# A change to a kernel

A Trainium2 kernel in raw Bass. Each change is traced through the code before it is run; then its result is given, and at the end why.

## The inputs

From the reference program:

~~~python
D_MODEL = 1024
BATCH = 1
SEQ = 256
DEPTH = 2
N_META = 16
N_MIXERS = 2
D_FF = 2816
CONV_WIDTH = 3
GLA_HEADS = 4
GLA_DK = D_MODEL // 2
GLA_DV = D_MODEL
GLA_HEAD_K = GLA_DK // GLA_HEADS
GLA_HEAD_V = GLA_DV // GLA_HEADS
GLA_GATE_RANK = 16
GLA_GATE_NORMALIZER = 16.0
GLA_CHUNK = 64
DEEPNORM_ALPHA = (2.0 * DEPTH) ** 0.25
DEEPNORM_BETA = (8.0 * DEPTH) ** -0.25
LN_EPS = 1e-5
RMS_EPS = 1e-6
N_CONV_LAYERS = (DEPTH + 1) // 2
N_GLA_LAYERS = DEPTH // 2
kernel_name = "hybrid_shortconv_gla_macaron_deepnorm"
_drawn_inputs = setup_inputs
def setup_inputs(seed: int = 0) -> dict:
    key = jax.random.key(seed)
    ks = jax.random.split(key, 16)
    nrm = jax.random.normal
    D, F = D_MODEL, D_FF
    gla_in_width = 2 * GLA_DK + 2 * GLA_DV + GLA_GATE_RANK
    return {
        "x": nrm(ks[0], (BATCH, SEQ, D), jnp.float32),
        "meta_tokens": nrm(ks[1], (N_META, D), jnp.float32),
        "ln_gain": 1.0 + 0.02 * nrm(ks[2], (DEPTH, 3, D), jnp.float32),
        "ln_bias": 0.02 * nrm(ks[3], (DEPTH, 3, D), jnp.float32),
        "ffn_w_in": nrm(ks[4], (DEPTH, 2, D, 2 * F), jnp.float32) * D ** -0.5,
        "ffn_w_out": nrm(ks[5], (DEPTH, 2, F, D), jnp.float32) * (F ** -0.5 * DEEPNORM_BETA),
        "conv_w_in": nrm(ks[6], (N_CONV_LAYERS, D, 3 * D), jnp.float32) * D ** -0.5,
        "conv_w": nrm(ks[7], (N_CONV_LAYERS, CONV_WIDTH, D), jnp.float32) * CONV_WIDTH ** -0.5,
        "conv_w_out": nrm(ks[8], (N_CONV_LAYERS, D, D), jnp.float32) * (D ** -0.5 * DEEPNORM_BETA),
        "gla_w_in": nrm(ks[9], (N_GLA_LAYERS, D, gla_in_width), jnp.float32) * D ** -0.5,
        "gla_w_gate_up": nrm(ks[10], (N_GLA_LAYERS, GLA_GATE_RANK, GLA_DK), jnp.float32) * GLA_GATE_RANK ** -0.5,
        "gla_b_gate": 0.01 * nrm(ks[11], (N_GLA_LAYERS, GLA_DK), jnp.float32),
        "gla_norm_w": 1.0 + 0.02 * nrm(ks[12], (N_GLA_LAYERS, GLA_HEAD_V), jnp.float32),
        "gla_w_out": nrm(ks[13], (N_GLA_LAYERS, GLA_DV, D), jnp.float32) * (GLA_DV ** -0.5 * DEEPNORM_BETA),
    }
def setup_inputs(seed=0):
    import zlib
    import numpy as np
    out = dict(_drawn_inputs(seed))
    spreads = {}
    factors = {'gla_b_gate': 8.0, 'gla_norm_w': 8.0}
    for name, (base, spread) in spreads.items():
        noise = np.random.default_rng([zlib.crc32(name.encode()), seed]).standard_normal(out[name].shape)
        drawn = base * np.exp(spread * noise) if base else spread * noise
        out[name] = __import__('jax').numpy.asarray(drawn.astype(out[name].dtype))
    for name, factor in factors.items():
        out[name] = (out[name] * factor).astype(out[name].dtype)
    return out
~~~

## The kernel

This version passes the check below. Parts that the changes do not touch are left out, as marked.

~~~python
from contextlib import ExitStack
import concourse.bass as bass
from concourse import mybir
F32 = mybir.dt.float32
F32R = mybir.dt.float32r
ALU = mybir.AluOpType
ACT = mybir.ActivationFunctionType
P = 128
LN_EPS = 1e-5
RMS_EPS = 1e-6
RING = 6
KU = 8
WARM = (4, 4, 8)
def hybrid_trunk(nc, x, meta_tokens, ln_gain, ln_bias, ffn_w_in, ffn_w_out, conv_w_in, conv_w,
                 conv_w_out, gla_w_in, gla_w_gate_up, gla_b_gate, gla_norm_w, gla_w_out, out):
    _, SEQ, D = x.shape
    META = meta_tokens.shape[0]
    DEPTH = ln_gain.shape[0]
# ... lines 19 to 21 left out
    T = META + SEQ
    KD = D // P
# ... lines 24 to 30 left out
    ALPHA = (2.0 * DEPTH) ** 0.25
# ... lines 32 to 41 left out
    UNITS = at
    CONV_PARTS = (1, 2, 0)
    FFN_NORM = [0, 2, 3, 5]
    CONV_NORM, GLA_NORM = 1, 4
    LAST_NORM = 3 * DEPTH - 1
    ctx = ExitStack()
    with ctx:
# ... lines 49 to 57 left out
        resid = sb("resid", [P, KD, T])
# ... lines 59 to 61 left out
        meanD = sb("meanD", [P, P])
# ... lines 63 to 65 left out
        total = sb("total", [P, T])
        total_sq = sb("total_sq", [P, T])
        sq = sb("sq", [P, 2, T])
        mean = sb("mean", [P, T])
        mean_sq = sb("mean_sq", [P, T])
# ... lines 71 to 74 left out
        h_f = sb("h_f", [P, 3, T])
# ... lines 76 to 107 left out
        b_sb = h_f
# ... lines 109 to 125 left out
        bank = [ctx.enter_context(nc.psum_tensor(f"bank{i}", [P, 512], F32)) for i in range(8)]
        raw_landed = [sem(f"raw_landed{i}") for i in range(RING)]
        hi_split, lo_split, unit_used = sem("hi_split"), sem("lo_split"), sem("unit_used")
# ... lines 129 to 133 left out
        xhi_ready, xlo_ready, resid_ready = sem("xhi_ready"), sem("xlo_ready"), sem("resid_ready")
        silu_ready, prod_ready = sem("silu_ready"), sem("prod_ready")
        midhi_ready, mid_ready = sem("midhi_ready"), sem("mid_ready")
        z_ready, shift_meaned, shift_copied = sem("z_ready"), sem("shift_meaned"), sem("shift_copied")
        shifted, sq_ready, total_ready, totals_ready = sem("shifted"), sem("sq_ready"), sem("total_ready"), sem("totals_ready")
        stat_ready, mean_copied, meansq_ready = sem("stat_ready"), sem("mean_copied"), sem("meansq_ready")
        centred, var_ready, std_ready, rstd_ready = sem("centred"), sem("var_ready"), sem("std_ready"), sem("rstd_ready")
        scaled_ready, h_ready = sem("scaled_ready"), sem("h_ready")
# ... lines 142 to 145 left out
        cum_made, b_copied, diffs_ready = sem("cum_made"), sem("b_copied"), sem("diffs_ready")
# ... lines 147 to 160 left out
        def conv_col(tap, m):
            return consts[:, bass.ds((12 + tap) * KD + m, 1)]
        def norm_col(vt):
            return consts[:, (12 + TAPS) * KD + vt:(12 + TAPS) * KD + vt + 1]
        def tokens(n):
            return slice(T - n, T)
# ... lines 167 to 179 left out
        def _(sp):
# ... lines 181 to 188 left out
            def load_ffn(f, n0):
                w_in = columns(ffn_w_in[f // 2, f % 2])
                w_out = columns(ffn_w_out[f // 2, f % 2])
                def tile_pair(n, t, step=0):
                    load(n, w_in[:, :, bass.ds(t * P, P)], step)
                    load(n + 1, w_in[:, :, bass.ds(F + t * P, P)], step)
                for t in range(4):
                    tile_pair(n0 + 2 * t, t)
                with sp.Fori(0, (KF - 4) // SETS) as i:
                    for j in range(SETS):
                        tile_pair(n0 + 8 + 2 * j, i * SETS + (4 + j), i)
                with sp.Fori(0, KD // 2) as i:
                    for j in range(2):
                        for u, (k0, k1) in enumerate(K_PARTS):
                            load(n0 + FFN_IN + 3 * j + u, w_out[:, k0:k1, bass.ds(i * 2 * P + j * P, P)], i)
# ... lines 204 to 219 left out
                load(n + 1 + m, w[:, :, c0:c0 + P])
            w = columns(gla_w_out[0])
            for m in range(KD):
                load(n + GLA_TILES + m, w[:, :, m * P:(m + 1) * P])
            load_ffn(3, unit0["f3"])
            for part in range(4):
                sp.wait_ge(out_copied, part + 1)
                b, cols = part % 2, slice(part // 2 * D // 2, (part // 2 + 1) * D // 2)
                sp.dma_start(out[0, b * P:(b + 1) * P, cols], out_tok[:, b, cols]).then_inc(out_stored, 16)
            sp.wait_ge(out_stored, 16 * 4)
        @block.gpsimd
        def _(pool):
            row = 0
            for source in (ln_gain.rearrange("l s (k p) -> (l s k) p", p=P),
                           ln_bias.rearrange("l s (k p) -> (l s k) p", p=P),
                           conv_w.rearrange("l s (k p) -> (l s k) p", p=P),
                           gla_norm_w.rearrange("l (k p) -> (l k) p", p=P)):
                pool.dma_start(const_rows[row:row + source.shape[0], :], source).then_inc(rows_landed, 16)
                row += source.shape[0]
            pool.dma_start(gate_up[0:RANK, :], gla_w_gate_up[0]).then_inc(gate_landed, 16)
            pool.dma_start(gate_up[RANK:RANK + 1, :], gla_b_gate).then_inc(gate_landed, 16)
            nc.gpsimd.memset(ident[:], 0.0).then_inc(ident_zeroed, 1)
            nc.gpsimd.memset(cum[:], 1.0 / 16.0).then_inc(ident_zeroed, 1)
            nc.gpsimd.memset(pick[:], 0.0).then_inc(pick_zeroed, 1)
            pool.wait_ge(ident_zeroed, 1)
            nc.gpsimd.affine_select(out=ident[:], in_=ident[:], compare_op=ALU.not_equal, fill=1.0, base=0,
                                    pattern=[[-1, P]], channel_multiplier=1).then_inc(masks_set, 1)
            pool.wait_ge(ident_zeroed, 2)
            pool.wait_ge(masks_set, 1)
            nc.gpsimd.affine_select(out=cum[:], in_=cum[:], compare_op=ALU.is_ge, fill=0.0, base=0,
                                    pattern=[[1, P]], channel_multiplier=-1).then_inc(masks_set, 1)
            pool.wait_ge(masks_set, 2)
            nc.gpsimd.memset(cum[0:CH, CH:P], 0.0).then_inc(masks_set, 1)
            pool.wait_ge(pick_zeroed, 1)
            for h in range(HEADS):
                pool.wait_ge(masks_set, h + 3)
                first_row = pick[h * 32:(h + 1) * 32, :]
# ... lines 257 to 262 stand in the diff
                pool.wait_ge(scores_copied, h + 1)
                s = sT[:, h % 2, :].rearrange("p (b i) -> p b i", i=P)
                nc.gpsimd.affine_select(out=s, in_=s, compare_op=ALU.is_ge, fill=0.0, base=0,
# ... lines 266 to 271 stand in the diff
                if n >= RING:
                    act.wait_ge(unit_used, n + 1 - RING + step * RING)
                act.wait_ge(raw_landed[n % RING], (step + (n // RING + 1)) * 16)
                nc.scalar.activation(w_hi[:, n % RING, :], raw[:, n % RING, :], ACT.Copy).then_inc(hi_split, 1)
            def square_chunk(q, mo, n_tok, step=0):
                cols = tokens(n_tok)
                if mo == 0:
                    act.wait_ge(shifted, q + 1)
                    nc.scalar.activation(total_sq[:, cols], resid[:, 0, cols], ACT.Square).then_inc(sq_ready, 1)
                    return
                act.wait_ge(z_ready, step * 2 + (KD * q + mo + 1))
                if mo >= 2:
                    act.wait_ge(totals_ready, step * 2 + ((KD - 2) * q + mo - 1))
                elif q:
                    act.wait_ge(stat_ready, 2 * q)
                nc.scalar.activation(sq[:, mo % 2, cols], resid[:, bass.ds(step * 2 + mo, 1), cols],
                                     ACT.Square).then_inc(sq_ready, 1)
            def copy_out(part):
                act.wait_ge(out_turned, part + 1)
# ... lines 291 to 298 stand in the diff
                    act.wait_ge(scaled_ready, KD * q + k + 1)
                    if q == LAST_NORM:
                        nc.scalar.activation(resid[:, k, cols], scaled[:, k % 3, cols], ACT.Identity,
                                             bias=ln_bias_col(q, k)).then_inc(h_ready, 1)
                        if k == KD // 2 + 1:
                            copy_out(0)
                        continue
                    nc.scalar.activation(x_hi[:, k, cols], scaled[:, k % 3, cols], ACT.Identity,
# ... lines 307 to 321 stand in the diff
                    if mo == 1:
# ... lines 323 to 330 stand in the diff
                    chunk(0)
                    chunk(1)
                    with act.Fori(0, (KD - 4) // 2) as i:
                        chunk(2, i)
                        chunk(3, i)
                    chunk(KD - 2)
                    chunk(KD - 1)
                else:
                    for mo in range(KD):
                        chunk(mo)
            def ffn(f, n0, n_tok):
                cols = tokens(n_tok)
                def silu(t, step=0):
                    g = KF * f + t
                    act.wait_ge(unit_used, step * RING + (n0 + 2 * t + 1))
                    if g >= SETS:
                        act.wait_ge(mid_ready, step * SETS + (g - SETS + 1))
                    nc.scalar.activation(silu_g[:, t % SETS, cols], bank[2 * (t % SETS)][:, 0:n_tok],
                                         ACT.Silu).then_inc(silu_ready, 1)
                def tile(t, step=0):
                    n = n0 + 2 * t
                    split_hi(n + RING, step)
                    silu(t, step)
                    split_hi(n + 1 + RING, step)
                silu(0)
                split_hi(n0 + RING)
                silu(1)
                for u in range(1, 4):
                    split_hi(n0 + u + RING)
                for t in range(2, 2 + SETS):
                    tile(t)
                with act.Fori(0, (KF - 4) // SETS - 1) as i:
                    for t in range(2 + SETS, 2 + 2 * SETS):
                        tile(t, i)
                tile(KF - 2)
                tile(KF - 1)
                out_projection(FFN_NORM[f], n0 + FFN_IN, 3, n_tok)
# ... lines 368 to 371 left out
            split_hi(0)
            for k in range(KD):
                act.wait_ge(h0_ready, k + 1)
                nc.scalar.activation(x_hi[:, k, :], resid[:, k, :], ACT.Copy).then_inc(xhi_ready, 1)
                if k == 3:
                    split_hi(1)
            for n in range(2, RING):
                split_hi(n)
# ... lines 380 to 382 left out
            nc.scalar.mul(resid[:], resid[:], ALPHA).then_inc(alpha_applied, 1)
# ... lines 384 to 387 left out
            def copy_u(m, step=0):
                act.wait_ge(unit_used, step * RING + (n0 + 3 * m + 2))
# ... lines 390 to 392 left out
            def conv_chunk(m, step=0):
                n = n0 + 3 * m
                split_hi(n + RING, step)
                copy_u(m, step)
                split_hi(n + 1 + RING, step)
                split_hi(n + 2 + RING, step)
            conv_chunk(0)
            conv_chunk(1)
            with act.Fori(0, KD // 2 - 1) as i:
                conv_chunk(2, i)
                conv_chunk(3, i)
            out_projection(CONV_NORM, n0 + 3 * KD, 1, T)
            ffn(1, unit0["f1"], T)
            ffn(2, unit0["f2"], T)
            n0 = unit0["gla"]
            act.wait_ge(gz_ones, 1)
            def gla_tile(j):
                act.wait_ge(unit_used, n0 + j + 1)
                ps = bank[j if j < 4 else j % 2]
                if j == 0:
                    nc.scalar.activation(gzT[0:RANK, :], ps[0:RANK, 0:T], ACT.Copy).then_inc(gla_evac, 1)
                elif j <= HEADS:
                    nc.scalar.activation(kT[:, j - 1, :], ps[:, 0:T], ACT.Copy).then_inc(gla_evac, 1)
                elif j <= 2 * HEADS:
                    nc.scalar.mul(qT[:, j - 1 - HEADS, :], ps[:, 0:SEQ], float(P) ** -0.5).then_inc(gla_evac, 1)
                elif j <= 2 * HEADS + KD:
                    v = j - 1 - 2 * HEADS
                    if v >= 2:
                        act.wait_ge(v_turned, v - 1)
                    nc.scalar.activation(vT[:, v % 2, :], ps[:, 0:T], ACT.Copy).then_inc(gla_evac, 1)
                else:
                    m = j - 1 - 2 * HEADS - KD
                    if m == 0:
                        act.wait_ge(log_a_ready, 2)
                    nc.scalar.activation(silu_out[:, m, :], ps[:, 0:SEQ], ACT.Silu).then_inc(gla_evac, 1)
                split_hi(n0 + j + RING)
            def softplus(stage):
                areas = [(soft[0:META, 0, :], log_a[0:META, 0, :]), (soft[:, 1:, :], log_a[:, 1:, :])]
                if stage == 0:
                    act.wait_ge(logits_copied, BLOCKS)
                    for s, a in areas:
                        nc.scalar.activation(s, a, ACT.Abs).then_inc(soft_step, 1)
                    act.wait_ge(soft_step, 2)
                    for s, a in areas:
                        nc.scalar.activation(s, s, ACT.Exp, scale=-1.0).then_inc(soft_step, 1)
                else:
                    act.wait_ge(soft_step, 4)
                    for s, a in areas:
                        nc.scalar.activation(s, s, ACT.Ln, bias=1.0).then_inc(soft_step, 1)
            def copy_b(h):
                act.wait_ge(cum_made, h + 1)
                if h >= 3:
                    act.wait_ge(exps_ready, 5 * (h - 2))
                    act.wait_ge(diffs_ready, 3 * (h - 2))
                nc.scalar.activation(b_sb[:, h % 3, :], bank[6 + h % 2][:, 0:T], ACT.Copy).then_inc(b_copied, 1)
            def decays(h):
                act.wait_ge(diffs_ready, 3 * h + 3)
                if h >= 1:
                    act.wait_ge(decayed, 2 * h)
                nc.scalar.activation(e_last[:], d_last[:, h % 2, :], ACT.Exp, scale=-1.0).then_inc(exps_ready, 1)
                nc.scalar.activation(e_buf[:, 0, :], d_ref[:, h % 3, :], ACT.Exp).then_inc(exps_ready, 1)
                nc.scalar.activation(e_buf[:, 1, :], d_ref[:, h % 3, :], ACT.Exp, scale=-1.0).then_inc(exps_ready, 1)
                nc.scalar.activation(e_buf[:, 2, :], b_sb[:, h % 3, META:T], ACT.Exp).then_inc(exps_ready, 1)
                nc.scalar.activation(decay[:, h, :], b_sb[:, h % 3, META - 1:KT0:CH], ACT.Exp).then_inc(exps_ready, 1)
            def copy_v(v):
                h, vt = v // VT, v % VT
                act.wait_ge(v_turned, v + 1)
                if h >= 2:
                    act.wait_ge(o_made, h - 1)
                half = slice(vt * P, (vt + 1) * P)
                nc.scalar.activation(v_tok[0:META, h % 2, 0, half], bank[5][0:META, SEQ:SEQ + P], ACT.Copy)
                nc.scalar.activation(v_tok[:, h % 2, 1:, half],
                                     bank[5][:, 0:SEQ].rearrange("p (b n) -> p b n", n=P), ACT.Copy).then_inc(v_tok_ready, 1)
            def copy_o(h):
                act.wait_ge(o_made, h + 1)
                o = o_sb[:, VT * h:VT * h + VT, :]
                nc.scalar.activation(o, bank[3][:].rearrange("p (v t) -> p v t", v=VT), ACT.Copy).then_inc(o_copied, 1)
                act.wait_ge(o_copied, h + 1)
                if h >= 1:
                    act.wait_ge(ms_made, h)
                nc.scalar.activation(o_sq[:], o, ACT.Square).then_inc(o_squared, 1)
            def root_ms(part):
                heads = slice(0, 96) if part == 0 else slice(96, P)
                act.wait_ge(ms_made, 3 if part == 0 else 4)
                nc.scalar.activation(rms[heads, :], bank[2][heads, 0:SEQ], ACT.Sqrt,
                                     bias=eps[heads, 1:2]).then_inc(rms_root, 1)
            def round_y(m):
                act.wait_ge(y_step, m + 1)
                nc.scalar.activation(y_hi[:, m, :], y_t[:, m % 2, :], ACT.Copy).then_inc(yhi_ready, 1)
            for j in range(GLA_TILES):
                gla_tile(j)
# ... lines 484 to 494 left out
                if 10 <= j < 10 + KD:
                    copy_v(j - 10)
                if j in (13, 15, 17, 19):
                    copy_o((j - 13) // 2)
                if j in (18, 20):
                    root_ms((j - 18) // 2)
                m = j - 1 - 2 * HEADS - KD
                if j >= 21:
                    round_y(2 * (j - 21))
                    round_y(2 * (j - 21) + 1)
            out_projection(GLA_NORM, n0 + GLA_TILES, 1, SEQ)
            ffn(3, unit0["f3"], SEQ)
        @block.vector
        def _(dve):
            def split_lo(n, step=0):
                dve.wait_ge(hi_split, step * RING + (n + 1))
                s = n % RING
                nc.vector.tensor_tensor(w_lo[:, s, :], raw[:, s, :], w_hi[:, s, :].bitcast(F32),
                                        ALU.subtract).then_inc(lo_split, 1)
            def take_shift(q, mo, n_tok, step=0):
                r = resid[:, bass.ds(step * 2 + mo, 1), tokens(n_tok)]
                nc.vector.tensor_tensor(r, r, shift[:, tokens(n_tok)], ALU.subtract).then_inc(shift_off, 1)
            def z_chunk(q, mo, n_tok, step=0):
                cols = tokens(n_tok)
                scale = 0.5 if q in FFN_NORM else 1.0
                z = resid[:, bass.ds(step * 2 + mo, 1), cols]
                if mo == 0:
                    if q == 0:
                        dve.wait_ge(alpha_applied, 1)
                    else:
                        dve.wait_ge(resid_ready, KD * q)
                if mo == 1:
                    dve.wait_ge(shift_meaned, q + 1)
                    nc.vector.tensor_copy(shift[:, cols], bank[4][:, 0:n_tok]).then_inc(shift_copied, 1)
                    dve.wait_ge(shift_copied, q + 1)
                    nc.vector.tensor_tensor(resid[:, 0:1, cols], resid[:, 0:1, cols], shift[:, cols],
                                            ALU.subtract).then_inc(shifted, 1)
# ... lines 532 to 549 stand in the diff
                                            ALU.subtract).then_inc(centred, 1)
                def x_low(k):
# ... lines 552 to 564 stand in the diff
                nc.vector.reciprocal(rstd[:, cols], std[:, cols]).then_inc(rstd_ready, 1)
                dve.wait_ge(rstd_ready, q + 1)
                for k in range(KD):
                    dve.wait_ge(centred, KD * q + k + 1)
                    if k >= 3:
                        dve.wait_ge(h_ready, KD * q + k - 2)
                    nc.vector.scalar_tensor_tensor(out=scaled[:, k % 3, cols], in0=resid[:, k, cols],
                                                   scalar=ln_gain_col(q, k), in1=rstd[:, cols], op0=ALU.mult,
                                                   op1=ALU.mult).then_inc(scaled_ready, 1)
                    if k + 2 < KD:
# ... lines 575 to 592 stand in the diff
                    chunk(0)
                    chunk(1)
                    with dve.Fori(0, (KD - 4) // 2) as i:
                        chunk(2, i)
                        chunk(3, i)
                    chunk(KD - 2)
                    chunk(KD - 1)
                else:
                    for mo in range(KD):
                        chunk(mo)
            def ffn(f, n0, n_tok):
                cols = tokens(n_tok)
                def gate_times_up(t, step=0):
                    g = KF * f + t
                    s = t % SETS
                    dve.wait_ge(silu_ready, step * SETS + (g + 1))
                    dve.wait_ge(unit_used, step * RING + (n0 + 2 * t + 2))
                    nc.vector.tensor_tensor(prod[:, s, cols], bank[2 * s + 1][:, 0:n_tok], silu_g[:, s, cols],
                                            ALU.mult).then_inc(prod_ready, 1)
                    dve.wait_ge(prod_ready, step * SETS + (g + 1))
                    at_t = bass.ds(step * SETS + t, 1)
                    nc.vector.tensor_copy(mid_hi[:, at_t, cols], prod[:, s:s + 1, cols]).then_inc(midhi_ready, 1)
                    dve.wait_ge(midhi_ready, step * SETS + (g + 1))
                    nc.vector.tensor_tensor(mid_lo[:, at_t, cols], prod[:, s:s + 1, cols],
                                            mid_hi[:, at_t, cols].bitcast(F32), ALU.subtract).then_inc(mid_ready, 1)
                def tile(t, step=0):
                    n = n0 + 2 * t
                    split_lo(n + RING, step)
                    gate_times_up(t, step)
                    split_lo(n + 1 + RING, step)
                gate_times_up(0)
                split_lo(n0 + RING)
                gate_times_up(1)
                for u in range(1, 4):
                    split_lo(n0 + u + RING)
                with dve.Fori(0, (KF - 4) // SETS) as i:
                    for t in range(2, 2 + SETS):
# ... lines 630 to 634 left out
            nc.vector.memset(meanD[:], 1.0 / D)
# ... lines 636 to 639 left out
            def take_x(k):
                dve.wait_ge(x_turned, k + 1)
                nc.vector.tensor_copy(resid[:, k, :], bank[k][:, 0:T]).then_inc(h0_ready, 1)
            def first_x_low(k):
                dve.wait_ge(xhi_ready, k + 1)
                nc.vector.tensor_tensor(x_lo[:, k, :], resid[:, k, :], x_hi[:, k, :].bitcast(F32),
# ... lines 646 to 648 left out
            split_lo(0)
# ... lines 650 to 654 left out
            for n in range(1, RING):
                split_lo(n)
# ... lines 657 to 661 left out
            def convolve(m, step=0):
# ... lines 663 to 667 left out
                at_m = bass.ds(mm, 1)
                t0, t1 = conv_t[:, 0:1, :], conv_t[:, 1:2, :]
                nc.vector.tensor_tensor(cu[:, s, TAPS - 1:TAPS - 1 + T], c_ps, u_sb[:, s, :], ALU.mult).then_inc(conv_step, 1)
                dve.wait_ge(conv_step, step * 12 + (done + 1))
                nc.vector.tensor_scalar(t0, cu[:, s:s + 1, 0:T], conv_col(0, mm), None, ALU.mult).then_inc(conv_step, 1)
                dve.wait_ge(conv_step, step * 12 + (done + 2))
                nc.vector.scalar_tensor_tensor(out=t1, in0=cu[:, s:s + 1, 1:1 + T], scalar=conv_col(1, mm), in1=t0,
                                               op0=ALU.mult, op1=ALU.add).then_inc(conv_step, 1)
                dve.wait_ge(conv_step, step * 12 + (done + 3))
                nc.vector.scalar_tensor_tensor(out=t0, in0=cu[:, s:s + 1, 2:2 + T], scalar=conv_col(2, mm), in1=t1,
                                               op0=ALU.mult, op1=ALU.add).then_inc(conv_step, 1)
                split_lo(n0 + 3 * m + 1 + RING, step)
                dve.wait_ge(conv_step, step * 12 + (done + 4))
                dve.wait_ge(unit_used, step * RING + (n0 + 3 * m + 3))
                nc.vector.tensor_tensor(t1, b_ps, t0, ALU.mult).then_inc(conv_step, 1)
# ... lines 683 to 687 left out
            def conv_chunk(m, step=0):
                n = n0 + 3 * m
                split_lo(n + RING, step)
                convolve(m, step)
                split_lo(n + 2 + RING, step)
            conv_chunk(0)
            conv_chunk(1)
            with dve.Fori(0, KD // 2 - 1) as i:
# ... lines 696 to 725 left out
            def apply_decays(h):
# ... lines 727 to 730 left out
                nc.vector.tensor_tensor(k_st[:, h % 2, :], kT[:, h, 0:KT0], e_last[:], ALU.mult).then_inc(kst_ready, 1)
                dve.wait_ge(exps_ready, 5 * h + 4)
                dve.wait_ge(gla_evac, 1 + 2 * HEADS)
                nc.vector.tensor_tensor(q_pos[:, h, :], qT[:, h, :], e_buf[:, 0, :], ALU.mult).then_inc(decayed, 1)
                dve.wait_ge(kst_ready, h + 1)
                nc.vector.tensor_tensor(kT[:, h, META:T], kT[:, h, META:T], e_buf[:, 1, :], ALU.mult)
                dve.wait_ge(decayed, 2 * h + 1)
                nc.vector.tensor_tensor(qT[:, h, :], qT[:, h, :], e_buf[:, 2, :], ALU.mult).then_inc(decayed, 1)
# ... lines 739 to 749 left out
            def states(h):
# ... lines 751 to 754 left out
                for c in range(NC):
# ... lines 756 to 760 left out
                    nc.vector.scalar_tensor_tensor(out=state[:, c, :], in0=state[:, c - 1, :],
                                                   scalar=decay[:, h, c:c + 1], in1=ps, op0=ALU.mult,
                                                   op1=ALU.add).then_inc(state_ready, 1)
# ... lines 764 to 767 left out
            def scale_o(h):
                dve.wait_ge(rms_spread, h + 1)
                for vt in range(VT):
                    o = o_sb[:, VT * h + vt, :]
                    nc.vector.scalar_tensor_tensor(out=o, in0=o, scalar=norm_col(vt), in1=bank[6 + h % 2][:, 0:SEQ],
                                                   op0=ALU.mult, op1=ALU.mult).then_inc(o_scaled, 1)
            def gate_output(m):
# ... lines 775 to 778 left out
                nc.vector.tensor_tensor(y_t[:, m % 2, :], o_sb[:, m, :], silu_out[:, m, :], ALU.mult).then_inc(y_step, 1)
# ... lines 780 to 783 left out
            for j in range(GLA_TILES):
                split_lo(n0 + j + RING)
# ... lines 786 to 812 left out
            out_projection(GLA_NORM, n0 + GLA_TILES, 1, SEQ)
            ffn(3, unit0["f3"], SEQ)
        @block.tensor
        def _(pe):
            def block_of(w, n, k):
                return w[:, n % RING, k * P:(k + 1) * P]
            def multiply(ps, n, source, cols, k0=0, k1=KU, first=True, last=True, step=0, ready=None):
                hi, lo = source
                pe.wait_ge(lo_split, step * RING + (n + 1))
                for k in range(k0, k1):
                    if ready is not None:
                        pe.wait_ge(ready[0], ready[1] + k + 1)
                    w_h, w_l = block_of(w_hi, n, k - k0), block_of(w_lo, n, k - k0)
                    nc.tensor.matmul(ps, w_h, hi[:, k, cols], start=first and k == k0, stop=False)
                    nc.tensor.matmul(ps, w_h, lo[:, k, cols], start=False, stop=False)
                    mm = nc.tensor.matmul(ps, w_l, hi[:, k, cols], start=False, stop=last and k == k1 - 1)
                mm.then_inc(unit_used, 1)
            def multiply_together(outs, n0, q):
                cols = tokens(outs[0].shape[-1])
                gen = q + 1
                for u in range(len(outs)):
                    pe.wait_ge(lo_split, n0 + u + 1)
                keep_warm(n0, WARM[0])
                pe.wait_ge(var_ready, q + 1)
                keep_warm(n0, WARM[1])
                pe.wait_ge(std_ready, q + 1)
                keep_warm(n0, WARM[2])
                for k in range(KD):
                    pe.wait_ge(xhi_ready, KD * gen + k + 1)
                    for u, ps in enumerate(outs):
                        nc.tensor.matmul(ps, block_of(w_hi, n0 + u, k), x_hi[:, k, cols], start=k == 0, stop=False)
                        nc.tensor.matmul(ps, block_of(w_lo, n0 + u, k), x_hi[:, k, cols], start=False, stop=False)
                    pe.wait_ge(xlo_ready, KD * gen + k + 1)
                    for u, ps in enumerate(outs):
                        mm = nc.tensor.matmul(ps, block_of(w_hi, n0 + u, k), x_lo[:, k, cols], start=False,
                                              stop=k == KD - 1)
                        if k == KD - 1:
                            mm.then_inc(unit_used, 1)
            def keep_warm(n, count):
                for _ in range(count):
# ... lines 853 to 862 stand in the diff
                pe.wait_ge(sq_ready, KD * (q + 1))
                nc.tensor.matmul(bank[5][:, 0:n_tok], meanD[:], sq[:, (KD - 1) % 2, cols], start=False,
                                 stop=True).then_inc(stat_ready, 1)
            def out_projection(q, n0, k_parts, source, ready, n_tok):
                shift_in = 0 if source[0].shape[2] == T else T - n_tok
                src_cols = slice(tokens(n_tok).start - shift_in, T - shift_in)
                cols = tokens(n_tok)
                parts = len(k_parts)
                def mean_of_first():
# ... lines 872 to 877 stand in the diff
                        pe.wait_ge(z_ready, step * 2 + (KD * q + mo - 1))
# ... lines 879 to 888 stand in the diff
                    with pe.Fori(0, (KD - 4) // 2) as i:
                        chunk(2, i)
                        chunk(3, i)
                    chunk(KD - 2)
                    chunk(KD - 1)
                else:
                    for mo in range(KD):
                        chunk(mo)
                statistics(q, n_tok)
            def ffn(f, n0, n_tok, q):
                cols = tokens(n_tok)
                def tile(t, step=0, ready=None):
                    g = KF * f + t
                    if t >= SETS:
                        pe.wait_ge(mid_ready, step * SETS + (g - SETS + 1))
                    for half in range(2):
                        multiply(bank[2 * (t % SETS) + half][:, 0:n_tok], n0 + 2 * t + half, (x_hi, x_lo), cols,
                                 step=step, ready=ready if half == 0 else None)
                if q is None:
                    tile(0, ready=(xlo_ready, 0))
                    turn_constants()
                    tile(1)
                else:
                    multiply_together([bank[b][:, 0:n_tok] for b in range(4)], n0, q)
                if q is None:
                    pe.wait_ge(consts_ready, 1)
                tile(2)
                tile(3)
                tile(4)
                with pe.Fori(0, (KF - 4) // SETS - 1) as i:
                    for t in range(5, 5 + SETS):
                        tile(t, i)
                tile(KF - 2)
                tile(KF - 1)
                out_projection(FFN_NORM[f], n0 + FFN_IN, K_PARTS, (mid_hi, mid_lo), (mid_ready, KF * f), n_tok)
            def turn_constants():
                n_rows = consts.shape[1]
# ... lines 926 to 950 left out
            with pe.Fori(0, KD // 2 - 1) as i:
# ... lines 952 to 957 left out
            main = tokens(SEQ)
# ... lines 959 to 1070 left out
            out_projection(GLA_NORM, n0 + GLA_TILES, [(0, KU)], (y_hi, y_lo), (y_ready, 0), SEQ)
            ffn(3, unit0["f3"], SEQ, GLA_NORM)
            for k in range(KD):
                pe.wait_ge(h_ready, KD * LAST_NORM + k + 1)
                for b in range(SEQ // P):
                    mm = nc.tensor.transpose(bank[2 * (k // (KD // 2)) + b][:, (k % (KD // 2)) * P:(k % (KD // 2) + 1) * P],
                                             resid[:, k, META + b * P:META + (b + 1) * P], ident[:])
# ... lines 1078 to 1100 left out
~~~

## The check

Each version is built for the chip and then run in the instruction-level simulator with its race detector on. The run must end, and the outputs must be finite and agree with the reference within bounds. A version can fail by a data race, a semaphore race, a deadlock, NaN or inf, wrong values, a read of memory that it has not written, or a refusal by the build. The simulator fills memory that was never written with NaN and refuses most reads of bytes that still belong to an earlier tile.

## Change 1, to the kernel above

~~~diff
--- before.py
+++ after.py
@@ -257,6 +257,34 @@
                 nc.gpsimd.affine_select(out=first_row, in_=first_row, compare_op=ALU.not_equal, fill=1.0, base=0,
                                         pattern=[[0, P]], channel_multiplier=1).then_inc(masks_set, 1)
             pool.wait_ge(masks_set, 3 + HEADS)
+            def add_up(q, n_tok):
+                cols = tokens(n_tok)
+                def chunk(mo, step=0):
+                    pool.wait_ge(z_ready, step * 2 + (KD * q + mo + 1))
+                    if mo >= 2:
+                        pool.wait_ge(total_ready, step * 2 + ((KD - 2) * q + mo - 1))
+                    before = resid[:, 0:1, cols] if mo == 1 else total[:, cols]
+                    nc.gpsimd.tensor_tensor(total[:, cols], before, resid[:, bass.ds(step * 2 + mo, 1), cols],
+                                            ALU.add).then_inc(total_ready, 1)
+                    pool.wait_ge(sq_ready, step * 2 + (KD * q + mo + 1))
+                    if mo >= 2:
+                        pool.wait_ge(totals_ready, step * 2 + ((KD - 2) * q + mo - 1))
+                    nc.gpsimd.tensor_tensor(total_sq[:, cols], total_sq[:, cols], sq[:, mo % 2, cols],
+                                            ALU.add).then_inc(totals_ready, 1)
+                chunk(1)
+                with pool.Fori(0, (KD - 4) // 2) as i:
+                    chunk(2, i)
+                    chunk(3, i)
+                chunk(KD - 2)
+            def next_residual(q, n_tok):
+                cols = tokens(n_tok)
+                for k in range(KD):
+                    pool.wait_ge(h_ready, KD * q + k + 1)
+                    nc.gpsimd.tensor_scalar(resid[:, k, cols], h_f[:, k % 3, cols], ALPHA, None,
+                                            ALU.mult).then_inc(resid_ready, 1)
+            for q in range(GLA_NORM):
+                add_up(q, T)
+                next_residual(q, T)
             for h in range(HEADS):
                 if h:
                     pool.wait_ge(scores_masked, 2 * h)
@@ -266,6 +294,9 @@
                                         pattern=[[0, NC // 2], [1, P]], channel_multiplier=-1).then_inc(scores_masked, 1)
                 pool.wait_ge(scores_masked, 2 * h + 1)
                 nc.gpsimd.memset(s[0:CH, :, CH:P], 0.0).then_inc(scores_masked, 1)
+            add_up(GLA_NORM, SEQ)
+            next_residual(GLA_NORM, SEQ)
+            add_up(LAST_NORM, SEQ)
         @block.scalar
         def _(act):
             def split_hi(n, step=0):
@@ -291,8 +322,13 @@
                 for b in range(SEQ // P):
                     nc.scalar.activation(out_tok[:, b, part * D // 2:(part + 1) * D // 2], bank[2 * part + b][:],
                                          ACT.Copy).then_inc(out_copied, 1)
-            def normalise(q, n_tok):
+            def normalise(q, n_tok, late):
+                def split_hi_late(i):
+                    if i < len(late):
+                        split_hi(late[i] + RING)
                 cols = tokens(n_tok)
+                act.wait_ge(stat_ready, 2 * q + 1)
+                nc.scalar.activation(mean_sq[:, cols], bank[4][:, 0:n_tok], ACT.Square).then_inc(meansq_ready, 1)
                 act.wait_ge(var_ready, q + 1)
                 nc.scalar.activation(std[:, cols], var[:, cols], ACT.Sqrt, bias=eps[:, 0:1]).then_inc(std_ready, 1)
                 for k in range(KD):
@@ -307,15 +343,22 @@
                                          bias=ln_bias_col(q, k)).then_inc(xhi_ready, 1)
                     if k >= 3:
                         act.wait_ge(xlo_ready, KD * (q + 1) + k - 2)
+                        act.wait_ge(resid_ready, KD * q + k - 2)
                     nc.scalar.activation(h_f[:, k % 3, cols], scaled[:, k % 3, cols], ACT.Identity,
                                          bias=ln_bias_col(q, k)).then_inc(h_ready, 1)
-                    act.wait_ge(h_ready, KD * q + k + 1)
-                    nc.scalar.mul(resid[:, k, cols], h_f[:, k % 3, cols], ALPHA).then_inc(resid_ready, 1)
+                    if k in (3, 5):
+                        split_hi_late((k - 3) // 2)
                 if q == LAST_NORM:
                     copy_out(1)
             def out_projection(q, n0, parts, n_tok):
                 def chunk(mo, step=0):
                     n = n0 + parts * mo
+                    if mo == KD - 1:
+                        if parts == 3 and n + RING < UNITS:
+                            split_hi(n + RING)
+                        square_chunk(q, mo, n_tok)
+                        normalise(q, n_tok, range(n + parts // 2, n + parts) if q != LAST_NORM else ())
+                        return
                     for u in range(parts - 1):
                         if n + u + RING < UNITS:
                             split_hi(n + u + RING, step)
@@ -323,8 +366,6 @@
                         square_chunk(q, 0, n_tok)
                     if mo >= 1:
                         square_chunk(q, mo, n_tok, step)
-                    if mo == KD - 1:
-                        normalise(q, n_tok)
                     if n + parts - 1 + RING < UNITS:
                         split_hi(n + parts - 1 + RING, step)
                 if parts == 3:
@@ -532,18 +573,11 @@
                     take_shift(q, 1, n_tok)
                 if mo >= 1:
                     dve.wait_ge(shift_off, step * 2 + ((KD - 1) * q + mo))
-                if mo >= 2:
-                    dve.wait_ge(sq_ready, step * 2 + (KD * q + mo))
-                    nc.vector.tensor_tensor(total_sq[:, cols], total_sq[:, cols], sq[:, (mo - 1) % 2, cols],
-                                            ALU.add).then_inc(totals_ready, 1)
                 nc.vector.scalar_tensor_tensor(out=z, in0=bank[6 + mo % 2][:, 0:n_tok], scalar=scale, in1=z,
                                                op0=ALU.mult, op1=ALU.add).then_inc(z_ready, 1)
                 if 1 <= mo < KD - 1:
                     take_shift(q, mo + 1, n_tok, step)
-                    dve.wait_ge(z_ready, step * 2 + (KD * q + mo + 1))
-                    before = resid[:, 0:1, cols] if mo == 1 else total[:, cols]
-                    nc.vector.tensor_tensor(total[:, cols], before, z, ALU.add).then_inc(total_ready, 1)
-            def normalise(q, n_tok):
+            def normalise(q, n_tok, late):
                 cols = tokens(n_tok)
                 def centre(k):
                     nc.vector.tensor_tensor(resid[:, k, cols], resid[:, k, cols], mean[:, cols],
@@ -552,13 +586,11 @@
                     dve.wait_ge(h_ready, KD * q + k + 1)
                     nc.vector.tensor_tensor(x_lo[:, k, cols], h_f[:, k % 3, cols], x_hi[:, k, cols].bitcast(F32),
                                             ALU.subtract).then_inc(xlo_ready, 1)
-                dve.wait_ge(stat_ready, 2 * q + 1)
-                nc.vector.tensor_copy(mean[:, cols], bank[4][:, 0:n_tok]).then_inc(mean_copied, 1)
-                dve.wait_ge(mean_copied, q + 1)
-                nc.vector.tensor_tensor(mean_sq[:, cols], mean[:, cols], mean[:, cols], ALU.mult).then_inc(meansq_ready, 1)
                 dve.wait_ge(stat_ready, 2 * q + 2)
                 dve.wait_ge(meansq_ready, q + 1)
                 nc.vector.tensor_tensor(var[:, cols], bank[5][:, 0:n_tok], mean_sq[:, cols], ALU.subtract).then_inc(var_ready, 1)
+                nc.vector.tensor_copy(mean[:, cols], bank[4][:, 0:n_tok]).then_inc(mean_copied, 1)
+                dve.wait_ge(mean_copied, q + 1)
                 centre(0)
                 centre(1)
                 dve.wait_ge(std_ready, q + 1)
@@ -575,18 +607,27 @@
                         centre(k + 2)
                     if k >= 1 and q != LAST_NORM:
                         x_low(k - 1)
+                    if k == 4 and len(late):
+                        split_lo(late[0] + RING)
                 if q != LAST_NORM:
                     x_low(KD - 1)
+                for n in late[1:]:
+                    split_lo(n + RING)
             def out_projection(q, n0, parts, n_tok):
                 def chunk(mo, step=0):
                     n = n0 + parts * mo
+                    if mo == KD - 1:
+                        if parts == 3 and n + RING < UNITS:
+                            split_lo(n + RING)
+                        dve.wait_ge(unit_used, n + parts)
+                        z_chunk(q, mo, n_tok)
+                        normalise(q, n_tok, range(n + parts // 2, n + parts) if q != LAST_NORM else ())
+                        return
                     for u in range(parts - 1):
                         if n + u + RING < UNITS:
                             split_lo(n + u + RING, step)
                     dve.wait_ge(unit_used, step * RING + (n + parts))
                     z_chunk(q, mo, n_tok, step)
-                    if mo == KD - 1:
-                        normalise(q, n_tok)
                     if n + parts - 1 + RING < UNITS:
                         split_lo(n + parts - 1 + RING, step)
                 if parts == 3:
@@ -853,10 +894,6 @@
                     nc.tensor.matmul(bank[6][:], block_of(w_hi, n, 0), w_hi[:, (n + 1) % RING, 0:512], start=True, stop=True)
             def statistics(q, n_tok):
                 cols = tokens(n_tok)
-                pe.wait_ge(total_ready, (KD - 2) * (q + 1))
-                nc.tensor.matmul(bank[4][:, 0:n_tok], meanD[:], total[:, cols], start=True, stop=False)
-                pe.wait_ge(totals_ready, (KD - 2) * (q + 1))
-                nc.tensor.matmul(bank[5][:, 0:n_tok], meanD[:], total_sq[:, cols], start=True, stop=False)
                 pe.wait_ge(z_ready, KD * (q + 1))
                 nc.tensor.matmul(bank[4][:, 0:n_tok], meanD[:], resid[:, KD - 1, cols], start=False,
                                  stop=True).then_inc(stat_ready, 1)
@@ -872,6 +909,11 @@
                     pe.wait_ge(z_ready, KD * q + 1)
                     nc.tensor.matmul(bank[4][:, 0:n_tok], mean128[:], resid[:, 0, cols], start=True,
                                      stop=True).then_inc(shift_meaned, 1)
+                def statistics_before_last():
+                    pe.wait_ge(total_ready, (KD - 2) * (q + 1))
+                    nc.tensor.matmul(bank[4][:, 0:n_tok], meanD[:], total[:, cols], start=True, stop=False)
+                    pe.wait_ge(totals_ready, (KD - 2) * (q + 1))
+                    nc.tensor.matmul(bank[5][:, 0:n_tok], meanD[:], total_sq[:, cols], start=True, stop=False)
                 def chunk(mo, step=0):
                     ps = bank[6 + mo % 2][:, 0:n_tok]
                     if mo >= 2:
@@ -879,10 +921,14 @@
                     for u, (k0, k1) in enumerate(k_parts):
                         if mo == 1 and parts == 3 and u == 1:
                             mean_of_first()
+                        if mo == KD - 1 and parts == 3 and u == 2:
+                            statistics_before_last()
                         multiply(ps, n0 + parts * mo + u, source, src_cols, k0, k1, u == 0, u == parts - 1, step,
                                  ready if mo == 0 else None)
                     if mo == 1 and parts == 1:
                         mean_of_first()
+                    if mo == KD - 1 and parts == 1:
+                        statistics_before_last()
                 if parts == 3:
                     chunk(0)
                     chunk(1)
~~~

### Trace

1. The hunks, in order.
 - Pool gains `add_up` and `next_residual`. They use `resid`, `total`, `total_sq`, `sq`, `h_f`, and semaphores `z_ready`, `total_ready`, `sq_ready`, `totals_ready`, `h_ready`, `resid_ready`. They run for q 0 to 3 before the head masks and for q 4 and 5 after.
 - Scalar `normalise` gains a bank 4 square into `mean_sq`, late splits and a `resid_ready` wait, and loses the `resid` multiply. Its `out_projection` gets its own last chunk.
 - Vector loses both running sums and squares no mean. It reads bank 5, then bank 4, and gets late splits.
 - Tensor moves the first two statistics matmuls into chunk 7.

2. Loop counts in `add_up`. KD is 8, so `chunk(1)`, two trips of 2 and 3, then `chunk(6)` cover mo = 1 to 6. Each semaphore rises by 6 per norm, which is what `pe.wait_ge(total_ready, (KD - 2) * (q + 1))` needs. For q = 1, mo = 3, step = 1 (chunk 5), the waits are z_ready 2+12 = 14 = 8+6 and total_ready 2+6+2 = 10 = 6+4. Both match.

3. Could the sum's first read of chunk 0 precede its shift? Chunk 1 waits z_ready 8q+2. On Vector the `shifted` subtraction is issued before z(1), and the Trainium skill describes the VectorE queue as strict FIFO, the next op normally held behind the pipeline flush. More firmly, `take_shift(q, 1)` and its `shift_off` wait precede z(1), and that increment comes after the `shifted` op. `take_shift(q, mo + 1)` touches only the next chunk, so it cannot alter the chunk being summed.

4. Reuse of `sq` and the totals. Square(mo) for mo >= 2 waits totals_ready 6q+mo-1, the add of mo-1, so slot mo%2, last consumed by mo-2 (for mo = 2, by chunk 6 of the previous norm, if any), is free. That add needs only square(mo-1), so no cycle. Square(1) waits stat_ready 2q, covering the prior matmul of slot 1. Rewriting `total` or `total_sq` follows z or `shifted` of q, which passes through `shift_meaned`, a later matmul than the ones that read the old totals; the TensorE page says matmuls complete in program order.

5. Legality. GpSimd cannot access PSUM; all new Pool operands (`resid`, `total`, `total_sq`, `sq`, `h_f`) are SBUF. Every Pool read stays on its own partitions, and same-buffer adds wait on their own semaphores. Shapes equal those of the removed Vector adds.

6. Banks 4 and 5. Do Scalar and Vector meet in bank 4? Scalar's square increments `meansq_ready`; Vector waits `meansq_ready` q+1 before reading bank 5 and then bank 4. The two bank 4 reads are ordered. The bank 4 matmul with `start=True` waits for total_ready 6(q+1), which is after Vector's copy of `shift`, so the bank is free. The intervening matmuls go to banks 6 and 7, so the accumulating flags in 4 and 5 survive.

7. Does Tensor wait in chunk 7 for something behind itself? It waits for adds of chunk 6, needing z(6) and square(6). Vector z(6) needs unit_used of chunk 6, already past. Scalar's two splits before square(6) need units of chunk 6 only. In the three-part case u = 0 and 1 of chunk 7 were split six units earlier. No cycle.

8. Late splits. For three parts, `range(n + 1, n + 3)` gives n+7 and n+8 after n+6; for one part `range(n, n + 1)` gives n+6. Order of n is kept on both engines. Scalar splits late[0] after k = 3 and Vector's matching split is after its k = 4; Scalar at k = 3 needs x_low(0) (Vector k = 1) and residual 0. No cycle. `multiply_together` of an FFN needs units n0 to n0+3, and with three parts n+6 is n0+3, already split before; with one part n+6 is n0+5. `keep_warm` reads slots of n0 and n0+1, not the late ones.

9. `next_residual` and `resid`. Pool writes resid[k] after h_ready, which follows Vector's `scaled` read of resid[k]. Vector's z(0) of the next norm waits `resid_ready` KD*q, so all eight multiplies precede any reuse of `resid`. That wait also orders Pool's h_f reads before the next norm's h_f writes, through z_ready.

10. Which h_f reads does Scalar itself wait for? In `normalise`, k >= 3 waits `act.wait_ge(resid_ready, KD * q + k - 2)`. At k = 7 and q = 3 that is 29: Pool's k = 0 to 4. Pool's reads for k = 5, 6, 7 (slots 2, 0, 1) remain open. Does the next writer of h_f always come behind z(0)?

11. Not after q = 3. The kernel has `b_sb = h_f`, and in the GLA part `copy_b(h)` writes `b_sb[:, h % 3, :]`. For h = 0 its only wait is `act.wait_ge(cum_made, h + 1)`; the extra waits apply for h >= 3. So copy_b(0) writes slot 0, the slot Pool reads at q = 3, k = 6 in `nc.gpsimd.tensor_scalar(resid[:, k, cols], h_f[:, k % 3, cols], ...)`.

12. Does another chain order them? Before the change the multiply was Scalar's own and preceded copy_b on that queue. Vector's x_low read is covered by `xlo_ready` through Tensor. Pool's multiply raises only `resid_ready`. After it Pool raises `scores_masked`, and later the sums of norm 4. Head 0's masking waits `scores_copied`, whose scores rest on the decays made from b_sb, so it cannot come before copy_b(0). Thus, of the signals that this kernel has, only a wait for `resid_ready` of at least 31 before copy_b(0) would order it. The printed one for norm 4 is in z(0), after the GLA part.

13. The lines of the GLA schedule on Scalar (484 to 494) and parts of Vector and Tensor there are left out. No printed line in the chain from `multiply_together` (`xhi_ready`, `xlo_ready`) through `gla_tile`, `softplus` and `copy_b` waits on Pool's multiply. Such a wait would have had little use while Scalar produced `resid`.

14. Values. The square of the mean from PSUM, the sums' order and the scaled residual are arithmetically as before; nothing reads unwritten memory. In time, Pool is likely long finished by copy_b(0), so the values could be right, but the accesses are unordered.

15. The sums, statistics and late splits hold. The one fault is Pool's last three h_f reads of norm 3 against the GLA's writes of the same bytes as b_sb. It is present on every schedule as a missing order, so the forecast is a data race reported on `h_f`; the doubt is a left-out wait.

Verdict before the run: it fails with a data race (chance of passing: 14 in 100).

### Result

The version failed with a data race.

~~~text
RaceCondition: Single-core race (core 0)
WRITE(h_f) without proper synchronization with prior op READ(h_f) which is Pool instruction #100, but this WRITE is only synchronized with Pool instructions through #98.
Prior Instruction I-1084 :  PL TensorScalarPtr wait:S[h_ready]>=31 out=[dt.float32@resid_set+1632:[[2176, 128], [1, 272]]] in=[dt.float32@h_f_set:[[816, 128], [1, 272]], 1.4142135623730951] op0=AluOpType.mult reverse0=False op1=AluOpType.bypass reverse1=False apply_transpose=False is_tensor_scalar_addr=False is_scalar_tensor_tensor=False is_tensor_tensor_scan=False negate_second_output=False  update:S[resid_ready]++1
Current Instruction I-2362 : ACT Activation wait:S[cum_made]>=1 out=[dt.float32@h_f_set:[[816, 128], [1, 272]]] in=[dt.float32@bank6_set:[[512, 128], [1, 272]], 0, 1, 0] func=ActivationFunctionType.Copy  update:S[b_copied]++1
~~~

## Trying a fix

Steps 10 to 12 found this fault: Pool #100, waiting `h_ready` 31 and writing `resid` at +1632 (6 × 272), is k = 6; #98 is k = 4, count 29. I-2362 is `copy_b(0)`. `copy_b` needs `resid_ready` 32, which covers slots 2, 0 and 1 at once.

~~~diff
--- before.py
+++ after.py
@@ -482,4 +482,6 @@
                         nc.scalar.activation(s, s, ACT.Ln, bias=1.0).then_inc(soft_step, 1)
             def copy_b(h):
+                if h == 0:
+                    act.wait_ge(resid_ready, KD * GLA_NORM)
                 act.wait_ge(cum_made, h + 1)
                 if h >= 3:
~~~

`KD * GLA_NORM` is 32, Pool's total after norm 3, so every later `copy_b` on Scalar's queue follows all its `h_f` reads. Those eight multiplies need only earlier `h_ready` counts, so no cycle arises. Increment 33 depends on norm 4's `h_ready`, after this wait. The remaining risk is a second race hidden by the first, perhaps through a buffer shared in left-out lines. Chance of passing: 85 in 100.

The patched version passed the check.

The run bears out the patch and its missing order; it was not run on a chip. It cures the fault, keeping the change. `copy_b(0)` needs 31, so 32 gives up its overlap with Pool's k = 7 multiply; `copy_b(1)`, which writes slot 1, is the first that needs 32. "need only earlier `h_ready` counts" omits queue order behind `add_up`, with its `z_ready`, `sq_ready` and total waits. "all its `h_f` reads" holds for norms 0 to 3; norm 4's come later.

## Why change 1 failed

Before the change `nc.scalar.mul(resid[:, k, cols], h_f[:, k % 3, cols], ALPHA)` read `h_f` on Scalar's own in-order queue, ahead of `copy_b`. The deciding rule is from the Trainium skill's architecture overview: engines run in parallel, ordered only by semaphores. A chip could therefore read overwritten bytes (not run).

The trace in hindsight. Steps 10 and 11 decided it: the wait of 29 leaves k = 5, 6 and 7 open, and `copy_b(0)` writes slot 0, read at k = 6. They hold, as does step 12's threshold of 31. Step 1 is loose in that `next_residual` does not run for q = 5, where Pool runs `add_up` alone. Step 4's "needs only" is false: the add of mo-1 also stands on Pool's queue behind the `total` add, which waits for z(mo-1), and from mo-1 = 2 on it waits for `totals_ready`; none of these waits for square(mo), so there is still no cycle. Step 6 names one bank too many: between the first and the last statistics matmuls only bank 7 is written, and only in the three-part case.

Step 13 rested on the left-out GLA schedule; the message settles that no hidden wait orders the pair. Step 12's remark that `xlo_ready` through Tensor covers the `x_low` read also leans on left-out lines. Step 14's timing was a guess and stays not run. The patched version keeps the whole change, so the sums, moved statistics matmuls and late splits passed the check with it.

To carry over. When a read moves to another engine, look up every alias of the buffer it reads (here `b_sb = h_f`). For each later writer under any name, count whether its waits, with those ahead of it on its queue, reach the last moved read of the bytes it writes.
